# A change to a kernel

A Trainium2 kernel in Tile for eight cores. Each change is traced through the code before it is run; then its result is given, and at the end why.

## The inputs

From the reference program:

~~~python
D_MODEL = 1024
BATCH = 1
SEQ = 1024
DEPTH = 1
CHUNK = 64
MEM_LEN = 256
CONV_DIM = D_MODEL
CONV_WIDTH = 3
SB_HEADS = 16
SB_HEAD_DIM = 64
SB_DIM = SB_HEADS * SB_HEAD_DIM
SB_BLOCK = 128
X_HEADS = 4
X_HEAD_DIM = 256
X_DIM = X_HEADS * X_HEAD_DIM
N_BRANCH = 3
D_FF = 4 * D_MODEL
EPS = 1e-6
IN_SPLITS = [CONV_DIM, CONV_DIM, CONV_DIM, SB_DIM, SB_DIM, SB_DIM, X_DIM, N_BRANCH * D_MODEL]
IN_COLS = int(sum(IN_SPLITS))
kernel_name = "hybrid_conv_stickbreaking_memxattn_block"
_drawn_inputs = setup_float32
def setup_float32(seed: int = 0) -> dict:
    key = jax.random.key(0)
    ks = jax.random.split(key, 20)
    f32 = jnp.float32
    def nrm(k, shape, fan_in):
        return jax.random.normal(k, shape, f32) * (fan_in ** -0.5)
    def gain(k, shape):
        return 1.0 + 0.02 * jax.random.normal(k, shape, f32)
    L = DEPTH
    return {
        "x": jax.random.normal(ks[0], (BATCH, SEQ, D_MODEL), f32),
        "mem": jax.random.normal(ks[1], (BATCH, MEM_LEN, D_MODEL), f32),
        "g_mix": gain(ks[2], (L, D_MODEL)),
        "g_mem": gain(ks[3], (L, D_MODEL)),
        "w_in": nrm(ks[4], (L, D_MODEL, IN_COLS), D_MODEL),
        "conv_w": nrm(ks[5], (L, CONV_WIDTH, CONV_DIM), CONV_WIDTH),
        "w_conv_out": nrm(ks[6], (L, CONV_DIM, D_MODEL), CONV_DIM),
        "w_sb_out": nrm(ks[7], (L, SB_DIM, D_MODEL), SB_DIM),
        "q_norm_g": gain(ks[8], (L, X_HEAD_DIM)),
        "k_norm_g": gain(ks[9], (L, X_HEAD_DIM)),
        "w_mem_kv": nrm(ks[10], (L, D_MODEL, 2 * X_DIM), D_MODEL),
        "w_x_out": nrm(ks[11], (L, X_DIM, D_MODEL), X_DIM),
        "w_out": nrm(ks[12], (L, D_MODEL, D_MODEL), D_MODEL),
        "g_mlp": gain(ks[13], (L, D_MODEL)),
        "w_up": nrm(ks[14], (L, D_MODEL, D_FF), D_MODEL),
        "w_down": nrm(ks[15], (L, D_FF, D_MODEL), D_FF),
    }
def setup_float32(seed=0):
    import zlib
    import numpy as np
    out = dict(_drawn_inputs(seed))
    spreads = {}
    factors = {'g_mix': 2.896, 'g_mem': 8.0, 'q_norm_g': 8.0, 'k_norm_g': 8.0, 'g_mlp': 12.154}
    for name, (base, spread) in spreads.items():
        noise = np.random.default_rng([zlib.crc32(name.encode()), seed]).standard_normal(out[name].shape)
        drawn = base * np.exp(spread * noise) if base else spread * noise
        out[name] = __import__('jax').numpy.asarray(drawn.astype(out[name].dtype))
    for name, factor in factors.items():
        out[name] = (out[name] * factor).astype(out[name].dtype)
    return out
def setup_inputs():
    return {k: jnp.asarray(v).astype(jnp.bfloat16) for k, v in setup_float32(0).items()}
~~~

## The kernel

This version passes the check below.

~~~python
import concourse.bass as bass
import concourse.tile as tile
from concourse import mybir
from concourse.masks import make_identity
BF = mybir.dt.bfloat16
F16 = mybir.dt.float16
F32 = mybir.dt.float32
ACT = mybir.ActivationFunctionType
ALU = mybir.AluOpType
AX = mybir.AxisListType
GROUPS = [list(range(8))]
EPS = 1e-6
ZMAX = 44.0
NBIG = 15
NBIG2 = 3
FILL = [(1, 1), (1, 1), (2, 1), (2, 1), (1, 1), (1, 1)] + [(2, 1)] * 8
def input_shard_spec():
    eight = ("core_a", "core_b", "hbm")
    return {
        "w_mem_kv": (None, None, eight),
        "conv_w": (None, None, eight),
        "x": (None, eight, None),
    }
def kernel(tc, ins, outs):
    nc = tc.nc
    ENG = mybir.EngineType
    with tc.manual_schedule(engines={ENG.PE, ENG.Activation, ENG.DVE, ENG.Pool, ENG.SP}):
        _kernel(tc, nc, ins, outs)
def _kernel(tc, nc, ins, outs):
    x = ins["x"][0]
    mem = ins["mem"][0]
    w_in = ins["w_in"][0]
    out = outs[0][0]
    chain = []
    def after(d, first):
        tc.add_manual_dep(
            d.ins, first.ins.name,
            mybir.DependencyInfo(mybir.DependencyClass.Sync, mybir.DependencyReason.DATA),
            reason="pace the loads",
        )
    pace = [3]
    def load(depth=0, **dma):
        d = nc.sync.dma_start(**dma)
        depth = depth or pace[0]
        if len(chain) >= depth:
            after(d, chain[-depth])
        chain.append(d)
    with (
        tc.tile_pool(name="const", bufs=1) as const,
        tc.tile_pool(name="keep", bufs=1) as keep,
        tc.tile_pool(name="wbig", bufs=NBIG) as wbig,
    ):
        psum_cm = tc.tile_pool(name="psum", bufs=1, space=bass.MemoryType.PSUM)
        psum = psum_cm.__enter__()
        def ps(name, shape=(128, 512), dt=F32, tag="ps", bufs=3):
            return psum.tile(list(shape), dt, tag=tag, name=name, bufs=bufs)
        def slot(name, pool=wbig):
            return pool.tile([128, 4096], BF, tag="w", name=name)
        def whalf(t, src, h):
            src = src.rearrange("(k p) n -> p k n", p=128)
            v = t[:].rearrange("p (k n) -> p k n", k=4)
            for q in range(2):
                load(out=v[:, 2 * q : 2 * q + 2, :], in_=src[:, 4 * h + 2 * q : 4 * h + 2 * q + 2, :])
            return v
        def wdown(t, i, h):
            src = ins["w_down"][0][:, 256 * i : 256 * i + 256].rearrange("(k p) n -> p k n", p=128)
            v = t[:].rearrange("p (k n) -> p k n", k=16)
            for q in range(2):
                load(out=v[:, 8 * q : 8 * q + 8, :], in_=src[:, 16 * h + 8 * q : 16 * h + 8 * q + 8, :])
            return v
        kvall = slot("kvall")[:].rearrange("p (r f) -> p r f", r=8)
        wt = {}
        wt["w_x_out"] = [slot(f"w_x_out{h}") for h in range(2)]
        hT = [slot(f"hT{h}")[:].rearrange("p (r k t) -> p r k t", r=8, k=4) for h in range(2)]
        for nm in ("w_conv_out", "w_sb_out", "w_out"):
            wt[nm] = [slot(f"{nm}{h}") for h in range(2)]
        pa_cm = tc.tile_pool(name="pha", bufs=1)
        pa = pa_cm.__enter__()
        p0_cm = tc.tile_pool(name="p0", bufs=1)
        p0 = p0_cm.__enter__()
        warm = p0.tile([128, 512], BF, name="warm")
        nc.vector.memset(warm[:], 0.0)
        pwarm = ps("pwarm")
        def spin(n, cols=512):
            for _ in range(n):
                nc.tensor.matmul(pwarm[:, 0:cols], warm[:, 0:128], warm[:, 0:cols], start=True, stop=True)
        memt = [p0.tile([128, 1024], BF, name=f"memt{i}") for i in range(2)]
        nc.scalar.dma_start(out=memt[0][:], in_=mem[0:128, :])
        nc.scalar.preload_act_table_set("natural_log_exp_and_others")
        xown = p0.tile([128, 1024], BF, name="xown")
        load(out=xown[:], in_=x)
        vga = const.tile([16, 128], BF, name="vga")
        for i, nm in enumerate(("g_mix", "g_mem")):
            nc.sync.dma_start(out=vga[8 * i : 8 * i + 8, :], in_=ins[nm].rearrange("o (k p) -> (o k) p", p=128))
        load(out=memt[1][:], in_=mem[128:256, :])
        wkv = p0.tile([128, 8, 256], BF, name="wkv")
        load(out=wkv[:], in_=ins["w_mem_kv"][0].rearrange("(k p) n -> p k n", p=128))
        sp_id = nc.sync.partition_id()
        wg = {}
        def load_win(name, group, parts=1):
            t = pa.tile([128, 8, 128], BF, tag="win", name="w_" + name, bufs=7)
            n = 8 // parts
            for i in range(parts):
                load(
                    out=t[:, n * i : n * i + n],
                    in_=w_in[128 * n * i : 128 * n * i + 128 * n, bass.ds(sp_id * 128 + group * 1024, 128)].rearrange(
                        "(k p) n -> p k n", p=128
                    ),
                )
            wg[name] = t
        load_win("q", 3)
        load_win("k", 4, 2)
        k_loads = chain[-2:]
        load_win("v", 5)
        ident = const.tile([128, 128], BF, name="ident")
        make_identity(nc, ident[:])
        vec = const.tile([15, 128], BF, name="vec")
        epsc = const.tile([128, 1], F32, name="epsc")
        nc.vector.memset(epsc[:], EPS)
        onesb = const.tile([128, 1], BF, name="onesb")
        nc.vector.memset(onesb[:], 1.0)
        tri = const.tile([128, 128], F16, name="tri")
        ones = const.tile([128, 128], F16, name="ones")
        msk = const.tile([128, 128], F32, name="msk")
        nc.vector.memset(ones[:], -1.0)
        nc.vector.memset(msk[:], ZMAX)
        gmix = const.tile([128, 16], F32, name="gmix")
        vcol = const.tile([128, 15], F32, name="vcol")
        gqk = const.tile([128, 2], F32, name="gqk")
        def rstd_of(pool, ss, n, width, name):
            r = pool.tile([128, width], F32, tag="rstd", name=name, bufs=4)
            nc.scalar.activation(out=r[:], in_=ss, func=ACT.Ln, scale=1.0 / n, bias=epsc[:])
            nc.scalar.activation(out=r[:], in_=r[:], func=ACT.Exp, scale=-0.5)
            return r
        ox = keep.tile([128, 8, 128], BF, name="ox")
        xoT = keep.tile([128, 8, 128], BF, name="xoT")
        mg = keep.tile([128, 8, 128], F32, name="mg")
        names = ("h0", "h1", "kv", "q", "g2", "u", "g0", "g1", "s")
        recv = {n: keep.tile([128, 8, 128], BF, name="recv_" + n)[:] for n in names[3:]}
        recv["kv"] = kvall
        for h in range(2):
            recv[f"h{h}"] = hT[h].rearrange("p r k t -> p r (k t)")
        qT = pa.tile([128, 1024], BF, name="qT")
        kT = pa.tile([128, 1024], BF, name="kT")
        vt = pa.tile([128, 8, 128], BF, name="vt")
        pay = pa.tile([128, 512], BF, name="pay")
        cc_cm = tc.collective(
            replica_groups=GROUPS, shared_outs=[recv[n] for n in names], sems=len(names) + 1, stream="a"
        )
        cc = cc_cm.__enter__()
        nc.gpsimd.dma_start(out=vec[8:10, :], in_=ins["q_norm_g"].rearrange("o (k p) -> (o k) p", p=128))
        nc.gpsimd.dma_start(out=vec[10:12, :], in_=ins["k_norm_g"].rearrange("o (k p) -> (o k) p", p=128))
        nc.gpsimd.dma_start(out=vec[0:8, :], in_=ins["g_mlp"].rearrange("o (k p) -> (o k) p", p=128))
        nc.gpsimd.dma_start(out=vec[12:15, :], in_=ins["conv_w"][0])
        def exchange(n, src, **how):
            sem = cc.sems[names.index(n)]
            local = cc.sems[-1] if n in ("h0", "h1") else None
            inc = cc.remote_dma_broadcast_einops(recv[n], src, remote_sem=sem, local_sem=local, **how)
            cc.wait_inc(sem, inc, acquire=[recv[n]])
        def a2a(n, src):
            exchange(n, src[:], rearrange="R P S F -> S P R F")
        spin(12, 256)
        pga = ps("pga", (128, 16), BF)
        nc.tensor.transpose(pga[:], vga[:], ident[0:16, 0:16])
        def stats(src, ss):
            junk = p0.tile([128, 1024], BF, tag="junk", name="junk", bufs=1)
            nc.scalar.activation(out=junk[:], in_=src[:], func=ACT.Square, accum_out=ss)
        def transp(src, dst, g, ks=range(8), tag="z"):
            pt = ps("pt", (128, 8, 128), BF, tag=tag, bufs=2 if tag == "z" else 3)
            for i, k in enumerate(ks):
                nc.tensor.transpose(pt[:, i, :], src[:, k * 128 : k * 128 + 128], ident[:])
            n = len(ks)
            if g is None:
                nc.scalar.activation(out=dst, in_=pt[:, 0:n, :], func=ACT.Copy)
            else:
                return nc.vector.tensor_tensor(
                    out=dst, in0=pt[:, 0:n, :], in1=g.unsqueeze(2).to_broadcast([128, n, 128]), op=ALU.mult
                )
        memT = p0.tile([128, 8, 256], BF, name="memT")
        mss = p0.tile([128, 2], F32, name="mss")
        oss = p0.tile([128, 2], F32, name="oss")
        orst = p0.tile([128, 1], F32, name="orst")
        ajunk = p0.tile([128, 1024], BF, name="ajunk")
        cut = 640
        nc.scalar.activation(out=ajunk[:, 0:cut], in_=xown[:, 0:cut], func=ACT.Square, accum_out=oss[:, 0:1])
        nc.vector.scalar_tensor_tensor(
            out=ajunk[:, cut:1024], in0=xown[:, cut:1024], scalar=1.0, in1=xown[:, cut:1024],
            op0=ALU.mult, op1=ALU.mult, accum_out=oss[:, 1:2],
        )
        nc.vector.tensor_scalar(
            out=oss[:, 1:2], in0=oss[:, 1:2], scalar1=1.0 / 1024, scalar2=EPS, op0=ALU.mult, op1=ALU.add
        )
        nc.vector.tensor_copy(out=gmix[:], in_=pga[:])
        nc.scalar.activation(out=orst[:], in_=oss[:, 0:1], func=ACT.Ln, scale=1.0 / 1024, bias=oss[:, 1:2])
        nc.scalar.activation(out=orst[:], in_=orst[:], func=ACT.Exp, scale=-0.5)
        hn = [p0.tile([128, 512], BF, name=f"hn{h}") for h in range(2)]
        hown = p0.tile([128, 8, 128], BF, name="hown")
        spin(16, 64)
        for h in range(2):
            nc.vector.tensor_scalar(
                out=hn[h][:], in0=xown[:, 512 * h : 512 * h + 512], scalar1=orst[:], scalar2=None, op0=ALU.mult
            )
        for h in range(2):
            pt = ps("pt", (128, 4, 128), BF, tag="z", bufs=2)
            for k in range(4):
                nc.tensor.transpose(pt[:, k, :], hn[h][:, k * 128 : k * 128 + 128], ident[:])
            if h == 0:
                t = nc.vector.tensor_tensor(
                    out=hown[:, 0:4, :], in0=pt[:], in1=gmix[:, 0:4].unsqueeze(2).to_broadcast([128, 4, 128]),
                    op=ALU.mult,
                )
                after(k_loads[0], t)
                for i in range(2):
                    stats(memt[i], mss[:, i : i + 1])
            else:
                for k in range(4):
                    nc.scalar.activation(
                        out=hown[:, 4 + k, :], in_=pt[:, k, :], func=ACT.Copy, scale=gmix[:, 4 + k : 5 + k]
                    )
            exchange(
                f"h{h}", hown[:, 4 * h : 4 * h + 4, :].rearrange("p k t -> p (k t)"), repeat="R P F -> S P R F"
            )
        nc.gpsimd.affine_select(
            out=tri[:], in_=ones[:], compare_op=ALU.is_ge, fill=0.0, base=0,
            pattern=[[-1, 128]], channel_multiplier=1,
        )
        nc.gpsimd.affine_select(
            out=msk[:], in_=msk[:], compare_op=ALU.is_gt, fill=-30000.0, base=0,
            pattern=[[1, 128]], channel_multiplier=-1,
        )
        load_win("xq", 6)
        for nm, g in (("ch", 0), ("cb", 1), ("cc", 2), ("g2", 9), ("g0", 7)):
            load_win(nm, g)
        W = {}
        W["w_x_out"] = [whalf(wt["w_x_out"][h], ins["w_x_out"][0], h) for h in range(2)]
        load_win("g1", 8)
        for nm in ("w_conv_out", "w_sb_out", "w_out"):
            W[nm] = [whalf(wt[nm][h], ins[nm][0], h) for h in range(2)]
        def wup_half(i, h, pool=wbig):
            return whalf(slot(f"wup{i}_{h}", pool), ins["w_up"][0][:, i * 1024 : i * 1024 + 1024], h)
        pace[0] = 2
        wup = [[wup_half(i, h) for h in range(2)] for i in range(4)]
        wdn = [[wdown(slot("wdn0_0"), 0, 0)], [], [], []]
        for i in range(2):
            t = transp(memt[i], memT[:, :, i * 128 : i * 128 + 128], gmix[:, 8:16], tag="z" if i else "ps")
        after(k_loads[1], t)
        rm = rstd_of(p0, mss[:], 1024, 2, "rm")
        pk = ps("pk", (128, 2, 256))
        buf = p0.tile([128, 2, 512], BF, name="buf")
        kvf = p0.tile([128, 2, 256], F32, name="kvf")
        kss = p0.tile([128, 2], F32, name="kss")
        kj = p0.tile([128, 256], BF, name="kj")
        for i in range(2):
            for k in range(8):
                nc.tensor.matmul(
                    pk[:, i, :], memT[:, k, i * 128 : i * 128 + 128], wkv[:, k, :], start=(k == 0), stop=(k == 7)
                )
            if i == 0:
                transp(xown, xoT[:], None)
        pv = ps("pv", (128, 15), BF)
        nc.tensor.transpose(pv[:, 0:15], vec[:], ident[0:15, 0:15])
        nc.vector.tensor_copy(out=vcol[:], in_=pv[:, 0:15])
        nc.vector.scalar_tensor_tensor(
            out=gqk[:], in0=vcol[:, 8:10], scalar=1.0 / 16.0, in1=vcol[:, 10:12], op0=ALU.mult, op1=ALU.mult
        )
        for i in range(2):
            nc.vector.tensor_scalar(
                out=kvf[:, i, :], in0=pk[:, i, :], scalar1=rm[:, i : i + 1], scalar2=None, op0=ALU.mult
            )
            nc.scalar.activation(out=kj[:], in_=kvf[:, i, :], func=ACT.Square, accum_out=kss[:, i : i + 1])
        nc.gpsimd.tensor_copy(out=buf[:, 1, :], in_=kvf[:].rearrange("p a b -> p (a b)"))
        rk = rstd_of(p0, kss[:], 256, 2, "rk")
        kn = p0.tile([128, 2, 256], BF, name="kn")
        for i in range(2):
            nc.vector.tensor_scalar(
                out=kn[:, i, :], in0=kvf[:, i, :], scalar1=rk[:, i : i + 1], scalar2=None, op0=ALU.mult
            )
        dv_id = nc.vector.partition_id()
        def kv_tail():
            pkt = ps("pkt", (128, 2, 256), BF)
            for i in range(2):
                for d in range(2):
                    nc.tensor.transpose(pkt[:, d, i * 128 : i * 128 + 128], kn[:, i, d * 128 : d * 128 + 128], ident[:])
            for d in range(2):
                nc.vector.tensor_scalar(
                    out=buf[:, 0, d * 256 : d * 256 + 256], in0=pkt[:, d, :], scalar1=gqk[:, d : d + 1],
                    scalar2=None, op0=ALU.mult,
                )
            nc.vector.tensor_copy(
                out=pay[:], in_=buf[:].rearrange("p a b -> p (a b)")[:, bass.ds((dv_id // 4) * 512, 512)]
            )
            cc.wait_inc(
                cc.sems[-1], 2 * nc.gpsimd.remote_dma_broadcast_local_sem_inc, acquire_for_writing=[hown[:]],
                block_collective=True,
            )
            exchange("kv", pay[:], repeat="R P F -> S P R F")
        def proj(name, j, done, p=None):
            p = ps("p_" + name)[:] if p is None else p
            def part(a):
                for k in range(4):
                    nc.tensor.matmul(
                        p.rearrange("p (r t) -> p r t", r=4), wg[name][:, 4 * a + k, :],
                        hT[a][:, 4 * j : 4 * j + 4, k, :], start=(a + k == 0), stop=(a + k == 4),
                    )
            part(0)
            yield
            part(1)
            done(p)
            yield
        pq = ps("p_q", (128, 2, 512), tag="z", bufs=2)
        def q_proj(j):
            def q_done(p):
                if j == 1:
                    nc.scalar.activation(out=qT[:, 0:512], in_=pq[:, 0, :], func=ACT.Copy, scale=0.125)
                    nc.vector.tensor_scalar(
                        out=qT[:, 512:1024], in0=pq[:, 1, :], scalar1=0.125, scalar2=None, op0=ALU.mult
                    )
            yield from proj("q", j, q_done, pq[:, j, :])
        def k_proj(j):
            def k_done(p):
                nc.vector.tensor_copy(out=kT[:, j * 512 : j * 512 + 512], in_=p[:])
            yield from proj("k", j, k_done)
        def v_proj(j):
            move = (lambda o, i: nc.scalar.activation(out=o, in_=i, func=ACT.Copy)) if j == 0 else (
                lambda o, i: nc.vector.tensor_copy(out=o, in_=i))
            p = ps("p_v", (128, 4, 128))
            for i in range(4):
                tt = 4 * j + i
                for k in range(8):
                    nc.tensor.matmul(
                        p[:, i, :], hT[k // 4][:, tt, k % 4, :], wg["v"][:, k, :], start=(k == 0), stop=(k == 7)
                    )
                if i % 2:
                    if i == 3:
                        move(vt[:, 4 * j : 4 * j + 4, :], p[:])
                    yield
        def run(g, n=10**6):
            for _ in range(n):
                if next(g, 0) == 0:
                    return
        Q = [q_proj(j) for j in range(2)]
        K = [k_proj(j) for j in range(2)]
        for g in Q + K:
            run(g, 1)
        for g in Q:
            run(g)
        kv_tail()
        for g in K:
            run(g)
        run(v_proj(0))
        p0_cm.__exit__(None, None, None)
        p1_cm = tc.tile_pool(name="p1", bufs=1, reuse_waits="tile")
        p1 = p1_cm.__enter__()
        def snd(name):
            return p1.tile([128, 8, 128], BF, tag="snd", name=name, bufs=4)
        def half(t, j):
            return t[:, 4 * j : 4 * j + 4, :].rearrange("p a b -> p (a b)")
        soon = []
        def later(*steps):
            soon.append(list(steps))
        def tick():
            for steps in list(soon):
                steps.pop(0)()
                if not steps:
                    soon.remove(steps)
        def xq_work():
            qxT = snd("qxT")
            for j in range(2):
                def done(p, j=j):
                    nc.vector.tensor_copy(out=half(qxT, j), in_=p[:])
                yield from proj("xq", j, done)
            a2a("q", qxT)
        def conv_work():
            cp = p1.tile([128, 1026], BF, name="cp")
            nc.gpsimd.memset(cp[:, 0:2], 0.0)
            uT = snd("uT")
            for j in range(2):
                lo = j * 512
                ch = p1.tile([128, 512], F32, tag="cv", name="ch", bufs=3)
                acc = p1.tile([128, 512], F32, tag="cv", name="acc", bufs=3)
                def h_done(p):
                    nc.vector.tensor_copy(out=ch[:], in_=p[:])
                def b_done(p):
                    nc.vector.tensor_copy(out=half(uT, j), in_=p[:])
                def c_done(p):
                    own = cp[:, lo + 2 : lo + 514]
                    nc.vector.tensor_tensor(out=own, in0=p[:], in1=ch[:], op=ALU.mult)
                    nc.gpsimd.tensor_scalar(
                        out=acc[:], in0=own, scalar1=vcol[:, 14:15], scalar2=None, op0=ALU.mult
                    )
                def taps(j=j, lo=lo, acc=acc):
                    for w in (1, 0):
                        nc.vector.scalar_tensor_tensor(
                            out=acc[:], in0=cp[:, lo + w : lo + w + 512], scalar=vcol[:, 12 + w : 13 + w], in1=acc[:],
                            op0=ALU.mult, op1=ALU.add,
                        )
                    nc.vector.tensor_tensor(out=half(uT, j), in0=half(uT, j), in1=acc[:], op=ALU.mult)
                yield from proj("ch", j, h_done)
                yield from proj("cb", j, b_done)
                yield from proj("cc", j, c_done)
                later(lambda: None, taps, *([lambda: a2a("u", uT)] if j else []))
        def cross_work():
            qx = recv["q"]
            qsq = p1.tile([128, 8, 128], BF, tag="a", name="qsq", bufs=3)
            nc.gpsimd.tensor_tensor(out=qsq[:], in0=qx, in1=qx, op=ALU.mult)
            yield
            yield
            pss = ps("pss", (128, 4))
            for h in range(4):
                for d in range(2):
                    nc.tensor.matmul(pss[:, h : h + 1], qsq[:, 2 * h + d, :], onesb[:], start=(d == 0), stop=(d == 1))
            rq = rstd_of(p1, pss[:], 256, 4, "rq")
            mx = p1.tile([128, 4], F32, name="mx")
            den = p1.tile([128, 4], F32, name="den")
            nm = p1.tile([128, 4], F32, name="nm")
            pr = p1.tile([128, 4, 256], BF, name="pr")
            for hh in range(2):
                h2s = slice(2 * hh, 2 * hh + 2)
                p = ps("psc", (128, 2, 256))
                for i in range(2):
                    h = 2 * hh + i
                    for d in range(2):
                        nc.tensor.matmul(
                            p[:, i, :], qx[:, 2 * h + d, :], kvall[:, h, d * 256 : d * 256 + 256],
                            start=(d == 0), stop=(d == 1),
                        )
                nc.vector.tensor_reduce(out=mx[:, h2s], in_=p[:], axis=AX.X, op=ALU.max)
                nc.vector.scalar_tensor_tensor(
                    out=nm[:, h2s], in0=mx[:, h2s], scalar=-1.0, in1=rq[:, h2s], op0=ALU.mult, op1=ALU.mult
                )
                yield
                for i in range(2):
                    h = 2 * hh + i
                    nc.scalar.activation(
                        out=pr[:, h, :], in_=p[:, i, :], func=ACT.Exp, bias=nm[:, h : h + 1], scale=rq[:, h : h + 1],
                        accum_out=den[:, h : h + 1],
                    )
                yield
                yield
            rden = p1.tile([128, 4], F32, name="rden")
            nc.vector.reciprocal(out=rden[:], in_=den[:])
            for h in range(4):
                nc.gpsimd.tensor_scalar(
                    out=pr[:, h, :], in0=pr[:, h, :], scalar1=rden[:, h : h + 1], scalar2=None, op0=ALU.mult
                )
            yield
            yield
            yield
            ppt = ps("ppt", (128, 8, 128), BF)
            for h in range(4):
                for m in range(2):
                    nc.tensor.transpose(ppt[:, 2 * h + m, :], pr[:, h, m * 128 : m * 128 + 128], ident[:])
            prT = p1.tile([128, 8, 128], BF, name="prT")
            nc.vector.tensor_copy(out=prT[:], in_=ppt[:])
            yield
            yield
            for hf in range(2):
                p = ps("pox", (128, 4, 128))
                for c in range(4):
                    h, d = 2 * hf + c // 2, c % 2
                    for m in range(2):
                        nc.tensor.matmul(
                            p[:, c, :], kvall[:, 4 + h, m * 256 + d * 128 : m * 256 + d * 128 + 128],
                            prT[:, 2 * h + m, :], start=(m == 0), stop=(m == 1),
                        )
                nc.vector.tensor_copy(out=ox[:, 4 * hf : 4 * hf + 4, :], in_=p[:])
                yield
        def gate_work(n):
            gT = snd("gT" + n)
            for j in range(2):
                def done(p, j=j):
                    t = p1.tile([128, 512], F32, tag="cv", name="gf", bufs=3)
                    nc.vector.tensor_scalar(out=t[:], in0=p[:], scalar1=-ZMAX, scalar2=None, op0=ALU.max)
                    steps = [
                        lambda: nc.scalar.activation(out=t[:], in_=t[:], func=ACT.Exp, scale=-1.0),
                        lambda: nc.scalar.activation(out=t[:], in_=t[:], func=ACT.Ln, bias=1.0),
                        lambda: nc.scalar.activation(out=half(gT, j), in_=t[:], func=ACT.Exp, scale=-1.0),
                    ]
                    later(*steps, *([lambda: a2a(n, gT)] if j else []))
                yield from proj(n, j, done)
        def mm_T(w, rhs, tile, hf, ks, cs=range(4)):
            for c in cs:
                col = (4 * hf + c) * 128
                for k in ks:
                    nc.tensor.matmul(
                        tile[:, c, :], w[k // 4][:, k % 4, col : col + 128], rhs[:, k, :],
                        start=(k == 0 and c == 0), stop=(k == 7), skip_group_check=True,
                    )
        def branch(i, bank, pool):
            w, rhs, g = (("w_x_out", ox, "g2"), ("w_conv_out", recv["u"], "g0"), ("w_sb_out", recv["s"], "g1"))[i]
            for hf in range(2):
                p = bank("py")
                for c in (0, 2):
                    mm_T(W[w], rhs, p, hf, range(8), range(c, c + 2))
                    if c == 0:
                        yield
                hs = slice(4 * hf, 4 * hf + 4)
                if i == 0:
                    nc.vector.tensor_tensor(out=mg[:, hs, :], in0=p[:], in1=recv[g][:, hs, :], op=ALU.mult)
                else:
                    t = pool.tile([128, 4, 128], F32, tag="cv", name="mt", bufs=3)
                    nc.vector.tensor_tensor(out=t[:], in0=p[:], in1=recv[g][:, hs, :], op=ALU.mult)
                    nc.vector.tensor_tensor(
                        out=(mg if i == 1 else mgb)[:, hs, :], in0=t[:], in1=mg[:, hs, :], op=ALU.add
                    )
                yield
        def ps_bank(name):
            return ps(name, (128, 4, 128))
        oT = snd("oT")
        units = [(0, b) for b in (3, 2, 1, 0)] + [(1, b) for b in range(7, -1, -1)]
        st = {}
        acc_s = {0: None, 1: None}
        po = {}
        def s1(n):
            j, b = units[n]
            c0 = max(0, 128 * b - 512 * j)
            z = ps("z", (128, 2, 512), tag="z", bufs=2)
            for h in range(2):
                nc.tensor.matmul(
                    z[:, h, c0:512], kT[64 * h : 64 * h + 64, b * 128 : b * 128 + 128],
                    qT[64 * h : 64 * h + 64, j * 512 + c0 : j * 512 + 512],
                    start=True, stop=False, skip_group_check=True,
                )
            cc0 = c0
            if 128 * b >= 512 * j:
                zd = z[:, :, c0 : c0 + 128]
                nc.vector.tensor_tensor(
                    out=zd, in0=zd, in1=msk[:].unsqueeze(1).to_broadcast([128, 2, 128]), op=ALU.min
                )
                cc0 = c0 + 128
            if cc0 < 512:
                zr = z[:, :, cc0:512]
                nc.vector.tensor_scalar(out=zr, in0=zr, scalar1=ZMAX, scalar2=None, op0=ALU.min)
            e = p1.tile([128, 2, 512], F32, tag="e", name="e", bufs=1)
            nc.scalar.activation(out=e[:, :, c0:512], in_=z[:, :, c0:512], func=ACT.Exp)
            st[n] = (z, e, c0)
        def s1b(n):
            z, e, c0 = st[n]
            s = p1.tile([128, 2, 512], F16, tag="s", name="s", bufs=3)
            nc.scalar.activation(out=s[:, :, c0:512], in_=e[:, :, c0:512], func=ACT.Ln, bias=1.0)
            st[n] = (z, s, c0)
        def s2(n):
            j, b = units[n]
            z, s, c0 = st[n]
            prev = acc_s[j]
            for h in range(2):
                nc.tensor.matmul(
                    z[:, h, c0:512], tri[:], s[:, h, c0:512], start=False, stop=prev is None, skip_group_check=True
                )
            if prev is not None:
                old, o0 = prev
                for h in range(2):
                    nc.tensor.matmul(
                        z[:, h, o0:512], ones[:], old[:, h, o0:512], start=False, stop=True, skip_group_check=True
                    )
            if b > 0:
                if prev is None:
                    acc_s[j] = (s, c0)
                else:
                    new = p1.tile([128, 2, 512], F16, tag="sps", name="sps", bufs=2)
                    nc.vector.tensor_tensor(
                        out=new[:, :, o0:512], in0=old[:, :, o0:512], in1=s[:, :, o0:512], op=ALU.add
                    )
                    if c0 < o0:
                        nc.vector.tensor_copy(out=new[:, :, c0:o0], in_=s[:, :, c0:o0])
                    acc_s[j] = (new, c0)
            a = p1.tile([128, 2, 512], BF, tag="a", name="a", bufs=3)
            nc.scalar.activation(out=a[:, :, c0:512], in_=z[:, :, c0:512], func=ACT.Exp)
            st[n] = (a, c0)
        def s3(n):
            j, b = units[n]
            a, c0 = st.pop(n)
            first = j not in po
            if first:
                po[j] = ps("po", tag="o", bufs=1)
            for h in range(2):
                nc.tensor.matmul(
                    po[j][64 * h : 64 * h + 64, c0:512], vt[:, b, 64 * h : 64 * h + 64], a[:, h, c0:512],
                    start=first, stop=b == 0, skip_group_check=True,
                )
            if b == 0:
                nc.scalar.activation(out=half(oT, j), in_=po[j][:], func=ACT.Copy)
        def fillers():
            yield from v_proj(1)
            yield from xq_work()
            C = conv_work()
            X = cross_work()
            for i in range(6):
                if i == 3:
                    next(X)
                next(C)
                yield
            def rest():
                yield from C
                yield from gate_work("g2")
                yield from gate_work("g0")
                yield from gate_work("g1")
            R = rest()
            while next(X, 0) is None:
                next(R, 0)
                yield
            yield from branch(0, ps_bank, p1)
            yield from R
        def ticking(g):
            for _ in g:
                tick()
                yield
        F = ticking(fillers())
        N = len(units)
        for n in range(N + 2):
            if n < N:
                s1(n)
            run(F, FILL[n][0])
            if 1 <= n <= N:
                s2(n - 1)
            if n < N:
                s1b(n)
            run(F, FILL[n][1])
            if n >= 2:
                s3(n - 2)
        a2a("s", oT)
        run(F)
        run(ticking(branch(1, ps_bank, p1)))
        cc_cm.__exit__(None, None, None)
        p1_cm.__exit__(None, None, None)
        pa_cm.__exit__(None, None, None)
        psum_cm.__exit__(None, None, None)
        psum_cm = tc.tile_pool(name="psumb", bufs=1, space=bass.MemoryType.PSUM, reuse_waits="tile")
        psum = psum_cm.__enter__()
        with (
            tc.tile_pool(name="phb", bufs=1, reuse_waits="tile") as pb,
            tc.tile_pool(name="wbig2", bufs=NBIG2, reuse_waits="tile") as wbig2,
        ):
            pace[0] = 3
            order = [(0, 1), (1, 0), (1, 1), (2, 0), (2, 1), (3, 0), (3, 1)]
            for n, (i, h) in enumerate(order):
                wdn[i].append(wdown(slot(f"wdn{i}_{h}", wbig2 if n < NBIG2 else wbig), i, h))
            def bank(name):
                return ps(name, (128, 4, 128), tag="b", bufs=6)
            mgb = pb.tile([128, 8, 128], BF, name="mgb")
            run(branch(2, bank, pb))
            x2 = pb.tile([128, 8, 128], BF, name="x2")
            h2 = pb.tile([128, 8, 128], BF, name="h2")
            xsq = pb.tile([128, 8, 128], BF, name="xsq")
            xg = pb.tile([128, 8, 128], BF, name="xg")
            nc.vector.tensor_tensor(
                out=xg[:], in0=xoT[:], in1=vcol[:, 0:8].unsqueeze(2).to_broadcast([128, 8, 128]), op=ALU.mult
            )
            late = []
            def x2_done(p, hf):
                for c in range(4):
                    k = 4 * hf + c
                    nc.vector.scalar_tensor_tensor(
                        out=h2[:, k, :], in0=p[:, c, :], scalar=vcol[:, k : k + 1], in1=xg[:, k, :],
                        op0=ALU.mult, op1=ALU.add,
                    )
                late.append((p, hf))
            px = [bank("px0"), bank("px1")]
            for hf in range(2):
                mm_T(W["w_out"], mgb, px[hf], hf, range(4))
            for hf in range(2):
                mm_T(W["w_out"], mgb, px[hf], hf, range(4, 8))
                x2_done(px[hf], hf)
            for p, hf in late:
                hs = slice(4 * hf, 4 * hf + 4)
                nc.vector.tensor_tensor(out=x2[:, hs, :], in0=p[:], in1=xoT[:, hs, :], op=ALU.add)
            nc.gpsimd.tensor_tensor(out=xsq[:], in0=x2[:], in1=x2[:], op=ALU.mult)
            aT = pb.tile([128, 32, 128], BF, name="aT")
            def up_done(i):
                def done(p, hf):
                    r = pb.tile([128, 4, 128], F32, tag="relu", name="relu", bufs=2)
                    nc.scalar.activation(out=r[:], in_=p[:], func=ACT.Relu)
                    nc.vector.tensor_tensor(
                        out=aT[:, 8 * i + 4 * hf : 8 * i + 4 * hf + 4, :], in0=r[:], in1=p[:], op=ALU.mult
                    )
                return done
            pu = [bank("pu0"), bank("pu1")]
            for hf in range(2):
                mm_T(wup[0], h2, pu[hf], hf, range(4))
            for hf in range(2):
                mm_T(wup[0], h2, pu[hf], hf, range(4, 8))
                up_done(0)(pu[hf], hf)
            for i in range(1, 4):
                for hf in range(2):
                    p = bank("pu")
                    mm_T(wup[i], h2, p, hf, range(8))
                    up_done(i)(p, hf)
            pms = ps("pms", (128, 1), tag="t", bufs=2)
            for k in range(8):
                nc.tensor.matmul(pms[:], xsq[:, k, :], onesb[:], start=(k == 0), stop=(k == 7))
            r2 = pb.tile([128, 1], F32, name="r2")
            nc.vector.tensor_scalar(out=r2[:], in0=pms[:], scalar1=1.0 / 1024, scalar2=EPS, op0=ALU.mult, op1=ALU.add)
            m2 = pb.tile([128, 1], F32, name="m2")
            nc.vector.tensor_copy(out=m2[:], in_=r2[:])
            nc.vector.reciprocal(out=r2[:], in_=r2[:])
            x2t = pb.tile([128, 1024], BF, name="x2t")
            pxt = ps("px2t", (128, 8, 128), BF, tag="t", bufs=2)
            for k in range(8):
                nc.tensor.transpose(pxt[:, k, :], x2[:, k, :], ident[:])
            nc.vector.tensor_copy(out=x2t[:], in_=pxt[:].rearrange("p a b -> p (a b)"))
            x2s = pb.tile([128, 256], BF, name="x2s")
            nc.vector.tensor_scalar(out=x2s[:], in0=x2t[:, 768:1024], scalar1=m2[:], scalar2=None, op0=ALU.mult)
            ev = [slot(f"every{c}") for c in range(2)]
            every = [t[:].rearrange("p (c r f) -> p c r f", c=2, r=8) for t in ev]
            with tc.collective(replica_groups=GROUPS, shared_outs=[t[:] for t in ev], sems=10, stream="b") as oc:
                out_r = out.rearrange("(r p) f -> p r f", p=128)
                def send(c, g, mine, ts, part):
                    dst = every[g // 2][ts, g % 2, :, part]
                    inc = oc.remote_dma_broadcast_einops(
                        dst, mine, remote_sem=oc.sems[c], local_sem=oc.sems[9], repeat="R P F -> S P R F"
                    )
                    oc.wait_inc(oc.sems[c], inc, acquire=[dst])
                def store(eng, g, ts):
                    eng.dma_start(out=out_r[ts, :, 256 * g : 256 * g + 256], in_=every[g // 2][ts, g % 2])
                for c in range(2):
                    cs = slice(128 * c, 128 * c + 128)
                    p = ps("pdn", (128, 128), tag="b", bufs=6)
                    for k in range(32):
                        nc.tensor.matmul(
                            p[:], aT[:, k, :], wdn[0][k // 16][:, k % 16, cs], start=(k == 0), stop=(k == 31)
                        )
                    mine = pb.tile([128, 128], BF, tag=f"mine{c}", name="mine", bufs=1)
                    nc.vector.scalar_tensor_tensor(
                        out=mine[:], in0=p[:], scalar=r2[:], in1=x2t[:, cs], op0=ALU.mult, op1=ALU.add
                    )
                    send(c, 0, mine[:], slice(0, 128), cs)
                ready = 0, slice(0, 128)
                pieces = [(128 * (c % 2) // 2, 256 * (c // 2), 128) for c in range(2, 7)] + [(64, 768, 64), (64, 896, 64)]
                for c, (t0, c0, n) in enumerate(pieces, 2):
                    g, ts, part = c0 // 256, slice(t0, t0 + 64), slice(c0 % 256, c0 % 256 + 2 * n)
                    scaled = {6: 0, 8: 1}.get(c)
                    p = [ps("pdn", (128, n), tag="b", bufs=6)[64 * i : 64 * i + 64, :] for i in range(2)]
                    for k in range(32):
                        for i in range(2):
                            w0 = part.start + n * i
                            nc.tensor.matmul(
                                p[i], aT[:, k, ts], wdn[g][k // 16][:, k % 16, w0 : w0 + n],
                                start=(k == 0), stop=(k == 31 and i != scaled), skip_group_check=True,
                            )
                            if k == 31 and i == scaled:
                                nc.tensor.matmul(
                                    p[i], ident[:, ts], x2s[:, w0 : w0 + n],
                                    start=False, stop=True, skip_group_check=True,
                                )
                    mine = pb.tile([128, 2 * n], BF, tag=f"mine{c}", name="mine", bufs=1)
                    for i in range(2):
                        cs = slice(n * i, n * i + n)
                        if i == scaled:
                            nc.scalar.activation(out=mine[ts, cs], in_=p[i], func=ACT.Copy, scale=r2[ts])
                        else:
                            nc.vector.scalar_tensor_tensor(
                                out=mine[ts, cs], in0=p[i], scalar=r2[ts], in1=x2t[ts, c0 + n * i : c0 + n * i + n],
                                op0=ALU.mult, op1=ALU.add,
                            )
                    send(c, g, mine[ts], ts, part)
                    if ready != (g, ts):
                        store(nc.scalar if c < 7 else nc.sync, *ready)
                    ready = g, ts
                store(nc.sync, *ready)
                oc.wait_inc(
                    oc.sems[9], 9 * nc.gpsimd.remote_dma_broadcast_local_sem_inc, block_collective=True,
                )
        psum_cm.__exit__(None, None, None)
~~~

## The check

Each version is built for the chip and then run in the instruction-level simulator with its race detector on. The run must end, and the outputs must be finite and agree with the reference within bounds. A version can fail by a data race, a semaphore race, a deadlock, NaN or inf, wrong values, a read of memory that it has not written, or a refusal by the build. The simulator fills memory that was never written with NaN and refuses most reads of bytes that still belong to an earlier tile. Tile gives a tile its slot at its first write; tiles of one tag take their slots in the order in which the code first writes them, while other ready work may be reordered; a deadlock over slots is found when the kernel is built.

## Change 1, to the kernel above

~~~diff
--- before.py
+++ after.py
@@ -13,7 +13,7 @@
 ZMAX = 44.0
 NBIG = 15
 NBIG2 = 3
-FILL = [(1, 1), (1, 1), (2, 1), (2, 1), (1, 1), (1, 1)] + [(2, 1)] * 8
+FILL = [(1, 1), (1, 1), (2, 1), (1, 0), (1, 1), (1, 1)] + [(2, 1)] * 8
 def input_shard_spec():
     eight = ("core_a", "core_b", "hbm")
     return {
@@ -356,6 +356,7 @@
         def half(t, j):
             return t[:, 4 * j : 4 * j + 4, :].rearrange("p a b -> p (a b)")
         soon = []
+        gates = []
         def later(*steps):
             soon.append(list(steps))
         def tick():
@@ -363,6 +364,8 @@
                 steps.pop(0)()
                 if not steps:
                     soon.remove(steps)
+            if gates:
+                gates.pop(0)()
         def xq_work():
             qxT = snd("qxT")
             for j in range(2):
@@ -467,6 +470,10 @@
                 yield
         def gate_work(n):
             gT = snd("gT" + n)
+            def last(j, t):
+                nc.scalar.activation(out=half(gT, j), in_=t[:], func=ACT.Exp, scale=-1.0)
+                if j:
+                    a2a(n, gT)
             for j in range(2):
                 def done(p, j=j):
                     t = p1.tile([128, 512], F32, tag="cv", name="gf", bufs=3)
@@ -474,9 +481,9 @@
                     steps = [
                         lambda: nc.scalar.activation(out=t[:], in_=t[:], func=ACT.Exp, scale=-1.0),
                         lambda: nc.scalar.activation(out=t[:], in_=t[:], func=ACT.Ln, bias=1.0),
-                        lambda: nc.scalar.activation(out=half(gT, j), in_=t[:], func=ACT.Exp, scale=-1.0),
+                        lambda: last(j, t),
                     ]
-                    later(*steps, *([lambda: a2a(n, gT)] if j else []))
+                    gates.extend(steps)
                 yield from proj(n, j, done)
         def mm_T(w, rhs, tile, hf, ks, cs=range(4)):
             for c in cs:
@@ -620,6 +627,8 @@
                 s3(n - 2)
         a2a("s", oT)
         run(F)
+        while gates:
+            tick()
         run(ticking(branch(1, ps_bank, p1)))
         cc_cm.__exit__(None, None, None)
         p1_cm.__exit__(None, None, None)
~~~

### Trace

1. The hunks in order.
- `FILL[3]` goes from `(2, 1)` to `(1, 0)`: how many filler trips run at n=3. It touches the interleaving of F with s1, s2 and s3, and so tags `a`, `snd`, `ps` and `cv`.
- `gates = []` is a new list.
- `tick()` also pops one entry of `gates`.
- `last(j, t)` joins the final Exp and the a2a of gT.
- `gates.extend(steps)` replaces `later(...)`: the gate steps become one serial queue over gf tiles (`cv`, 3 slots) and gT (`snd`, 4 slots).
- `while gates: tick()` drains the queue before branch(1).

2. Trip count of F. v_proj(1) yields 2, xq_work 4 and the conv loop 6, which makes 12. X after its first yield has 1 + 2·3 + 3 + 2 + 2 = 14 more, each paired with one `next(R, 0)`. branch(0) yields 4. R has 6 (rest of C) + 12 (three gates) = 18, of which 14 ran beside X, so 4 remain. F totals 12+14+4+4 = 34. New cumulative FILL by n: 2, 4, 7, 8, 10, 12, 15, 18, 21, 24, 27, 30, 33, 36. So F ends in n=13, and the list keeps its 14 entries for the 14 trips. `run(F, 0)` is an empty range.

3. Gate queue by hand, numbering trips from the start of R (trip r is F trip 12+r while X runs). C takes 1 to 6. The g2 halves finish at 8 and 10, the g0 halves at 12 and 14, branch(0) takes 15 to 18, and the g1 halves finish at 20 and 22. Each `done` extends the queue by 3 before that trip's tick, so pops run from tick 8 without a gap: half 1 at 8, 9, 10; half 2 at 11, 12, 13; half 3 at 14, 15, 16; half 4 at 17, 18, 19; half 5 at 20, 21, 22. Three steps are left for the drain, and they include a2a g1. The drain loop pops once per call, so it ends.

4. Does branch(0) read `recv["g2"]` before the exchange that fills it has been written in the code? `exchange` emits `cc.wait_inc(sem, inc, acquire=[recv[n]])` inside `last` for g2's j=1, at tick 13. branch(0)'s first `in1=recv[g][:, hs, :]` comes in trip 16. The acquire precedes the read by three trips. The old list (four steps from trip 10) also reached it at 13.

5. Do g0 and g1 arrive in time? a2a g0 falls at tick 19, and branch(1), its reader, runs after the loop. a2a g1 falls in the drain; its reader is branch(2), in the next phase. `cc_cm.__exit__` follows branch(1), so no exchange is issued outside its collective. a2a s is written before a2a g1, as it was when branch(1)'s ticks carried the tail. Each name uses `cc.sems[names.index(n)]` once, so no semaphore gains a second increment or waiter.

6. Could the slower queue deadlock tag `cv`? Its order is ch0, acc0, ch1, acc1, gf1 to gf6, mt, mt, with 3 slots. Half m is released by its third step, 3m-th in the queue. gf4 (written in trip 14) reuses gf1, whose last ACT read is at tick 10. gf5 (trip 20) reuses gf2, last read at 13. gf6 (trip 22) reuses gf3, last read at 16. gf1 reuses acc0, and gf2 reuses ch1, last read in the `c_done` of trip 6. gf3 reuses acc1, whose taps run at tick 7. The DVE write always follows the releasing ACT or DVE instruction in the code, so neither in-order queue closes a cycle.

7. Would mt in branch(1) meet an unread gf? mt1 reuses gf4, released at 19, and mt2 reuses gf5, released at 22. gf6 is drained before branch(1) starts: `while gates:` precedes `run(ticking(branch(1, ps_bank, p1)))`. branch(0) has i == 0 and makes no mt.

8. Tag `snd`, 4 slots. qxT is first written at F trip 4, uT at trip 10 (n=4), and oT at the end of n=5 by s3(3). gT of g2 is first written at R trip 10, of g0 at 16, of g1 at 22. gT g0 takes qxT's slot; a2a q was emitted at F trip 7. gT g1 takes uT's slot; a2a u was emitted at R tick 8. Both sends are emitted long before. oT is the third tile and fits a free slot.

9. Tag `a`, 3 slots, where FILL does alter the order. qsq is written at F trip 10. That was in n=3, after s2(2); now it is the second run of n=4, after s2(3). The order becomes a0, a1, a2, a3, qsq, a4, a5, a6. a3 takes a0, read by s3(0) at n=2. qsq takes a1, read by s3(1) at n=3. a4 (n=5) takes a2, read by s3(2) at n=4. a5 (n=6) takes a3, read at n=5. a6 (n=7) takes qsq, whose pss matmuls come in X's third next, F trip 14, in n=6. Every release is emitted before its successor, and Pool's wait for a1 rests only on PE work already issued.

10. Is vt or q data late because of fewer trips at n=3? v_proj(1) ends at trip 2, in n=0; s3 first needs vt blocks 4 to 7 at n=6. a2a q is at trip 7, in n=2, before qsq at n=4. The s, e, sps and z tags lie in the main loop and keep their order. Fillers keep their own order, so `ps` tiles meet the same sequence with the same immediate readers.

11. Closures: `done` binds `j=j`, and `t` is local to each `done` call; `last` gets both when the lambda runs, and `gT` belongs to its own gate_work call. So the Exp at j=0 writes columns 0 to 511 and at j=1 the rest, before the a2a in the same call. The activations are unchanged in operands: fp32 SBUF in place, bf16 out, Exp and Ln, both in the `natural_log_exp_and_others` set according to the Trainium skill's ScalarE page. ACT gets Exp, Ln, Exp of one t in that order. The dependencies are tracked per tile, so waits follow from the emission order. Values cannot differ.

12. Across cores, DVE's branch(0) wait for g2 sits at trip 16, and every core's send depends only on ACT and Pool work from trip 13 or earlier, so no ring of waits forms.

13. Weighing: no fault follows. The riskiest access is branch(0)'s read of `recv["g2"]`, closed by `last` emitting a2a at tick 13; next is the reuse of `cv`, closed by the counts 10 < 14, 13 < 20 and 16 < 22. The forecast is that the version passes.

Verdict before the run: it passes the check (chance of passing: 93 in 100).

### Result

The version passed the check.

## Why change 1 passed

A near version read memory that it had not written, or went out of bounds:

~~~text
concourse.bass_interp.WorkerFailure: Worker process crashed during simulation: 1 (exit code 1), 2 (exit code 1), 3 (exit code 1), 4 (exit code 1), 5 (exit code 1), 6 (exit code 1), 7 (exit code 1), 8 (exit code 1)
Worker 1 raised RuntimeError: Attempt to read data for sbuf tensor recv_g1_174 (id: 43) accessed memory that's uninitialized
(The other workers' errors are in this exception's `raised`, and on stderr.)
~~~

From that version to this one:

~~~diff
--- before.py
+++ after.py
@@ -471,4 +471,8 @@
         def gate_work(n):
             gT = snd("gT" + n)
+            def last(j, t):
+                nc.scalar.activation(out=half(gT, j), in_=t[:], func=ACT.Exp, scale=-1.0)
+                if j:
+                    a2a(n, gT)
             for j in range(2):
                 def done(p, j=j):
@@ -478,9 +482,7 @@
                         lambda: nc.scalar.activation(out=t[:], in_=t[:], func=ACT.Exp, scale=-1.0),
                         lambda: nc.scalar.activation(out=t[:], in_=t[:], func=ACT.Ln, bias=1.0),
-                        lambda: nc.scalar.activation(out=half(gT, j), in_=t[:], func=ACT.Exp, scale=-1.0),
+                        lambda: last(j, t),
                     ]
                     gates.extend(steps)
-                    if j:
-                        gates.append(lambda: a2a(n, gT))
                 yield from proj(n, j, done)
         def mm_T(w, rhs, tile, hf, ks, cs=range(4)):
@@ -626,4 +628,6 @@
         a2a("s", oT)
         run(F)
+        while gates:
+            tick()
         run(ticking(branch(1, ps_bank, p1)))
         cc_cm.__exit__(None, None, None)
~~~

The easiest place to break is the gate `g1`: a step left in `gates` is an exchange never issued. Each `tick()` pops one entry. From tick 8 to tick 22 of the `R` trips, that is 15 pops by the end of `run(F)`. `branch(1, ...)` yields four times, so it offers four more, 19 in all.

The near version queued seven entries per gate, 3 + 3 plus `gates.append(lambda: a2a(n, gT))`, 21 in total, with no drain. The last two, the final Exp of `g1` and its `a2a`, were never popped. No send filled `recv["g1"]` and no `wait_inc` acquired it, and `branch(2, bank, pb)` reads it: the message names `recv_g1` as uninitialized.

Here `last` folds the send into the third step, so 18 entries exist. Three remain after `run(F)`, and `while gates:` pops them before `branch(1)` and `cc_cm.__exit__`. Either edit alone would suffice by the count (18 ≤ 19, or a drain of six); no run of either alone is shown.

The deciding rule comes from the code: a queued closure emits instructions only when popped. `g2` is sent at tick 13, before its first read in trip 16.

On a chip. No chip run of this version is shown, and a pass in the simulator leaves that open.

The trace in hindsight. The forecast was right. Steps 3 and 5 decided it: 15 pops during F, "Three steps are left for the drain", with the send of g1 among them and its reader in branch(2).

Two counts are off by one, harmlessly. Step 6: "whose taps run at tick 7" is false; the `later` call for j=1 comes on resuming in R trip 7, tick 7 pops `lambda: None`, and the taps run at tick 8, still before gf3 in trip 12. Step 8: "emitted at R tick 8" is false; the send of u is at tick 9, still before gT g1 at 22. Step 12's "only on ACT and Pool work" leaves out the PE matmuls and DVE max of R trips 7 to 10 that feed the g2 Exps; they too precede trip 16, so its conclusion stands.

The pass settles the `cv`, `snd` and `a` slot doubts for the build and simulator. No step rests on left-out lines.

To carry over. When deferred steps move to a queue popped once per tick, count entries against the ticks that remain before the first reader of what each entry produces, and find the line that drains the rest.
